# A change to a kernel

A Trainium2 kernel in Tile. Each change is traced through the code before it is run; then its result is given, and at the end why.

## The inputs

From the reference program:

~~~python
D_MODEL = 1024
BATCH = 1
SEQ = 512
DEPTH = 1
DEC_BATCH = 8
DEC_SEQ = 4
PAST_LEN = 256
PAGE_SIZE = 128
A_GROUPS = ((128, 1), (512, 4), (2048, 16))
A_HEADS_PER_GROUP = 4
A_HEADS = 12
A_HEAD_DIM = 128
A_WIDTH = A_HEADS * A_HEAD_DIM
A_OUT = A_HEADS_PER_GROUP * A_HEAD_DIM
A_BLOCK = 128
G_HEADS = 8
G_DK = 128
G_DV = 128
G_QK = G_HEADS * G_DK
G_V = G_HEADS * G_DV
G_CONV_CH = 2 * G_QK + G_V
G_CONV = 4
G_CHUNK = 64
N_BRANCH = 2
D_FF = 2816
NORM_EPS = 1e-6
IN_SIZES = (A_WIDTH, A_WIDTH, A_WIDTH, G_CONV_CH, G_V, G_HEADS, G_HEADS, N_BRANCH * D_MODEL)
IN_WIDTH = 3 * A_WIDTH + G_CONV_CH + G_V + 2 * G_HEADS + N_BRANCH * D_MODEL
kernel_name = 'hybrid_dilated_attn_gated_deltanet_step'
_drawn_inputs = setup_inputs
def setup_inputs(seed: int = 0) -> dict:
    key = jax.random.key(seed)
    ks = jax.random.split(key, 24)
    f32 = jnp.float32
    nrm = lambda k, shape, scale: jax.random.normal(k, shape, f32) * scale
    gain = lambda k, shape: 1.0 + 0.02 * jax.random.normal(k, shape, f32)
    wins = [min(w, PAST_LEN) for (w, _) in A_GROUPS]
    kv_shape = lambda wb: (DEPTH, DEC_BATCH, wb, 2, A_HEADS_PER_GROUP, A_HEAD_DIM)
    dt = jnp.exp(jax.random.uniform(ks[14], (DEPTH, G_HEADS), f32, math.log(1e-3), math.log(0.1)))
    return {
        'x_prompt': nrm(ks[0], (BATCH, SEQ, D_MODEL), 1.0),
        'x_sample': nrm(ks[1], (DEC_BATCH, DEC_SEQ, D_MODEL), 1.0),
        'cache_kv_w128': nrm(ks[2], kv_shape(wins[0]), 1.0),
        'cache_kv_w512': nrm(ks[3], kv_shape(wins[1]), 1.0),
        'cache_kv_w2048': nrm(ks[4], kv_shape(wins[2]), 1.0),
        'state_conv': nrm(ks[5], (DEPTH, DEC_BATCH, G_CONV - 1, G_CONV_CH), 1.0),
        'state_ssm': nrm(ks[6], (DEPTH, DEC_BATCH, G_HEADS, G_DK, G_DV), 0.1),
        'norm_ffn1': gain(ks[7], (DEPTH, D_MODEL)),
        'w_ffn1_gu': nrm(ks[8], (DEPTH, D_MODEL, 2 * D_FF), D_MODEL ** -0.5),
        'w_ffn1_down': nrm(ks[9], (DEPTH, D_FF, D_MODEL), D_FF ** -0.5),
        'norm_mix': gain(ks[10], (DEPTH, D_MODEL)),
        'w_in': nrm(ks[11], (DEPTH, D_MODEL, IN_WIDTH), D_MODEL ** -0.5),
        'conv_w': nrm(ks[12], (DEPTH, G_CONV, G_CONV_CH), G_CONV ** -0.5),
        'gdn_a_log': jnp.log(jax.random.uniform(ks[13], (DEPTH, G_HEADS), f32, 1.0, 16.0)),
        'gdn_dt_bias': dt + jnp.log(-jnp.expm1(-dt)),
        'gdn_norm': gain(ks[15], (DEPTH, G_DV)),
        'w_proj_a': nrm(ks[16], (DEPTH, A_OUT, D_MODEL), A_OUT ** -0.5),
        'w_proj_b': nrm(ks[17], (DEPTH, G_V, D_MODEL), G_V ** -0.5),
        'w_out': nrm(ks[18], (DEPTH, D_MODEL, D_MODEL), D_MODEL ** -0.5),
        'norm_ffn2': gain(ks[19], (DEPTH, D_MODEL)),
        'w_ffn2_gu': nrm(ks[20], (DEPTH, D_MODEL, 2 * D_FF), D_MODEL ** -0.5),
        'w_ffn2_down': nrm(ks[21], (DEPTH, D_FF, D_MODEL), D_FF ** -0.5),
        'norm_out': gain(ks[22], (D_MODEL,)),
    }
def setup_inputs(seed=0):
    import zlib
    import numpy as np
    out = dict(_drawn_inputs(seed))
    spreads = {}
    factors = {'norm_ffn1': 4.404,
     'gdn_norm': 47.125,
     'norm_ffn2': 7.503,
     'norm_out': 7.927,
     'cache_kv_w128': 6.884,
     'cache_kv_w512': 3.975,
     'cache_kv_w2048': 3.232}
    for name, (base, spread) in spreads.items():
        noise = np.random.default_rng([zlib.crc32(name.encode()), seed]).standard_normal(out[name].shape)
        drawn = base * np.exp(spread * noise) if base else spread * noise
        out[name] = __import__('jax').numpy.asarray(drawn.astype(out[name].dtype))
    for name, factor in factors.items():
        out[name] = (out[name] * factor).astype(out[name].dtype)
    return out
~~~

## The kernel

This version passes the check below. Parts that the changes do not touch are left out, as marked.

~~~python
import math
from contextlib import ExitStack
import ml_dtypes
import numpy as np
import concourse.bass as bass
import concourse.tile as tile
from concourse import mybir
F32 = mybir.dt.float32
F32R = mybir.dt.float32r
I32 = mybir.dt.int32
AF = mybir.ActivationFunctionType
ALU = mybir.AluOpType
AX = mybir.AxisListType
P = 128
DM = 1024
KT = 8
NPR = 512
NSA = 32
NT = 544
NH = 272
FT = 22
FB = 11
EPS = 1e-6
NEG = -1.0e30
SCALE = 128.0 ** -0.5
SLOPES = [2.0 ** (-8.0 * (i + 1) / 12.0) for i in range(12)]
DIL = (1, 4, 16)
GRP = 4
CHUNK = 8
RING = 4096
C_KA, C_VA, C_QKV, C_Z, C_B, C_A, C_GATE = 1536, 3072, 4608, 7680, 8704, 8712, 8720
CFG = dict(S=62, S2=4, G=4, G2=8, RAW=2, U3=3, H=10, HM=4, LA=4, LAG=3.0, SLACK=0.0, BANKS=3, PRE=4, LOV=("pa", "pb"), CV=0, WARM=6, W2=2, DUE=2, RES=0, RQ="gpsimd")
MIX_ORDER = [("p", 0), ("a", 0), ("p", 1), ("a", 1), ("p", 2), ("p", 3), ("a", 2), ("a", 3)]
MIX_ORDER += [("z", n) for n in range(6)] + [("t", 0), ("t", 1)] + [("z", n) for n in (6, 7)]
class Meter:
    def __init__(self, nc):
        self.t = dict.fromkeys(("vector", "scalar", "gpsimd", "tensor", "sync", "dma"), 0.0)
        self.ready, self.used = {}, {}
        self.step_end = 0.0
        for n in ("vector", "scalar", "gpsimd", "tensor", "sync"):
            setattr(self, n, Metered(self, getattr(nc, n), n))
    def note(self, eng, op, args, kw):
        outs = [kw[k] for k in ("out", "accum_out") if isinstance(kw.get(k), bass.AP)]
        ins = [v for k, v in kw.items() if k not in ("out", "accum_out") and isinstance(v, bass.AP)]
        pos = [a for a in args if isinstance(a, bass.AP)]
        if "out" in kw:
            ins += pos
        else:
            outs, ins = pos[:1] + outs, ins + pos[1:]
        n = max(math.prod(a.shape[1:]) for a in (outs + ins if eng == "vector" else outs))
        psum = any(a.space == bass.MemoryType.PSUM for a in ins)
        name = lambda a: a.tensor.name
        z = (0.0, eng)
        hold = [self.used.get(name(a), z) for a in outs]
        if op == "dma_start":
            hold = [d for d in hold if d[1] != eng]
        dep = max(d + self.lag(e, eng) for d, e in [self.ready.get(name(a), z) for a in ins] + hold)
        t0 = max(self.t[eng], dep)
        if op == "dma_start":
            self.t[eng] = t0 + (0.53 if eng == "sync" else 1.0)
# ... lines 61 to 83 left out
    def lag(src, dst):
        if src == dst:
            return {"vector": 0.13, "gpsimd": 0.06}.get(src, 0.0)
        if src == "tensor":
            return 0.2
        return 0.25 if dst == "tensor" else 0.14
    def when(self, a):
        return self.ready[a.tensor.name][0] + 0.25
class Metered:
    def __init__(self, meter, eng, name):
        self.meter, self.eng, self.name = meter, eng, name
    def __getattr__(self, op):
        f = getattr(self.eng, op)
        def call(*args, **kw):
            r = f(*args, **kw)
            self.meter.note(self.name, op, args, kw)
            return r
        return call
class Plan:
    def __init__(self):
        self.tiles = []
        self.ids = {}
    def tid(self, mat, k, c0):
        key = (mat, k, c0)
        if key not in self.ids:
            self.ids[key] = len(self.tiles)
            self.tiles.append(key)
        return self.ids[key]
    def col(self, mat, ks, c0):
        return [self.tid(mat, k, c0) for k in ks]
def stagger(n, tail, head=0):
    out = [(i, h) for h in range(2) for i in range(head)]
    for i in range(head, n - tail):
        out += [(i, 0), (i, 1)]
    out += [(i, h) for h in range(2) for i in range(n - tail, n)]
    return out
def make_plan():
    pl = Plan()
    units = []
    def ffn(which):
        gu, dn = f"w_ffn{which}_gu", f"w_ffn{which}_down"
        for b in range(2):
            order = stagger(FB, 0, 2 if b == 0 else 0) if (which, b) != (1, 0) else stagger(FB, 2, 2)
            for f, h in order:
                f += b * FB
                units.append(("g", which, f, h, pl.col(gu, range(KT), f * P)))
                units.append(("u", which, f, h, pl.col(gu, range(KT), (FT + f) * P)))
            for n, h in stagger(KT, 0 if b == 0 else 2 if which == 1 else 4):
                units.append(("d", which, b, n, h, pl.col(dn, range(b * FB, b * FB + FB), n * P)))
    def gates(n):
        for ab in range(2):
            for h in range(2):
                units.append(("gate", n, ab, h, pl.col("w_in", range(KT), C_GATE + ab * 1024 + n * P)))
# ... lines 137 to 155 left out
    for n0 in range(0, 8, 2):
        for n in (n0, n0 + 1):
            if ("t", n) not in MIX_ORDER:
                gates(n)
        for n, h in stagger(2, 2 if n0 == 6 else 0):
            units.append(("pa", n0 + n, h, pl.col("w_proj_a", range(4), (n0 + n) * P)))
            units.append(("pb", n0 + n, h, pl.col("w_proj_b", range(8), (n0 + n) * P)))
    for n, h in stagger(8, 2, 2):
        units.append(("wo", n, h, pl.col("w_out", range(8), n * P)))
    ffn(2)
    return pl, units
def consts():
    i = np.arange(P)
    ident = np.eye(P, dtype=np.float32)
    tri = (i[:, None] <= i[None, :]).astype(np.float32)
    negm = np.where(i[:, None] <= i[None, :], 0.0, NEG).astype(np.float32)
    blk4 = i // 4
    same = blk4[:, None] == blk4[None, :]
    tri_s = (same & (i[:, None] <= i[None, :])).astype(np.float32)
    neg_s = np.where(same & (i[:, None] <= i[None, :]), 0.0, NEG).astype(np.float32)
    ones_s = same.astype(np.float32)
    hb = (blk4[:, None] == np.arange(32)[None, :]).astype(np.float32)
    mb = ((i // 4 % 8)[:, None] == np.arange(8)[None, :]).astype(np.float32)
    mh = ((i // 32)[:, None] == np.arange(4)[None, :]).astype(np.float32)
    b32 = i // 32
    m1 = ((b32[:, None] % 2 == 1) & (b32[None, :] == b32[:, None] - 1)).astype(np.float32)
    m2 = ((i[:, None] >= 64) & (i[None, :] < 64)).astype(np.float32)
    one = np.ones((P, P), np.float32)
    nn = i[:, None] - i[None, :]
    t0 = [np.where(nn <= 0, -(nn + 128.0), NEG).astype(np.float32), np.where(nn >= 0, -1.0 * nn, NEG).astype(np.float32)]
    t1 = np.where(nn >= 0, -4.0 * nn, NEG).astype(np.float32)
    t2 = np.where((nn >= 0) & (nn % 4 == 0), -4.0 * nn, NEG).astype(np.float32)
    row = np.arange(P)
    b, s = row // 4 % 8, row % 4
# ... lines 190 to 195 left out
    nb, ns = np.arange(32) // 4, np.arange(32) % 4
    okb = nb[None, :] == b[:, None]
    n0 = np.where(okb & (ns[None, :] <= s[:, None]), -(s[:, None] - ns[None, :]), NEG)
    n1 = np.where(okb & (ns[None, :] == s[:, None]), 0.0, NEG)
    ts = np.concatenate([s0, s1, s2, n0, n1, n1], 1).astype(np.float32)
    cs = np.array([[SLOPES[4 * g + r // 32] / SCALE for g in range(3)] for r in row], np.float32)
    mats = np.concatenate([ident, tri, negm, tri_s, neg_s, ones_s, m1, m2, one, hb, mb, mh, cs], 1)
    at = np.concatenate(t0 + [t1, t2, ts], 1)
    eye32 = np.repeat(np.eye(32, dtype=np.float32).reshape(4, 256), 32, 0)
    return np.ascontiguousarray(mats), at.astype(ml_dtypes.bfloat16), np.ascontiguousarray(eye32)
def layer(tc, A):
    nc = tc.nc
    pl, units = make_plan()
    with ExitStack() as ctx:
        ctx.enter_context(tc.manual_schedule())
        cp = ctx.enter_context(tc.tile_pool(name="cp", bufs=1))
        sp = ctx.enter_context(tc.tile_pool(name="sp", bufs=1))
        pp = ctx.enter_context(tc.tile_pool(name="pp", bufs=1, space=bass.MemoryType.PSUM))
        dp = ctx.enter_context(tc.tile_pool(name="dp", bufs=1, space=bass.MemoryType.DRAM))
        b = Builder(tc, nc, A, pl, units, cp, sp, pp, dp)
        b.build()
        b.phase.close()
class Builder:
    def __init__(self, tc, nc, A, pl, units, cp, sp, pp, dp):
        self.tc, self.nc, self.A, self.pl, self.units = tc, Meter(nc), A, pl, units
        self.cp, self.sp, self.pp, self.dp = cp, sp, pp, dp
        self.uid = 0
        self.groups = {}
        self.raws = {}
        self.next_group = 0
        self.next_raw = 0
        self.side = []
        self.due, self.rings = {}, {}
        self.last = False
        self.busy = set()
        self.nps = 0
        self.in_mix = False
        self.plan_groups()
        self.live = 0
        self.banks = []
        self.phase = ExitStack()
        self.enter_phase("f1")
    def room(self, keeps):
        return max([v for v in self.rest.values() if keeps or v < 16], default=0)
    def need(self, n, keeps=False, room=None, spare=0):
        while self.live + n + (self.room(keeps) if room is None else room) + spare > CFG["S"]:
            yield "w"
        self.live += n
    def until(self, ok):
        k = 0
        while not ok():
            assert k < 20000 and self.side, self.stuck()
            self.force()
            k += 1
    def reserve(self, n):
        self.until(lambda: self.live + n + self.room(True) <= CFG["S"])
        self.live += n
    def free(self, n):
        self.live -= n
    def enter_phase(self, name):
        self.phase.close()
        self.phase = ExitStack()
        self.mp = self.phase.enter_context(self.tc.tile_pool(name=name, bufs=1))
    def nm(self, s):
        self.uid += 1
        return f"{s}_{self.uid}"
    def S(self, shape=(P, NT), dt=F32, name="s"):
        return self.sp.tile(list(shape), dt, tag="S", name=self.nm(name), bufs=CFG["S"])
    def S2(self, i, shape=(P, NT), dt=F32, name="s2"):
        return self.T(shape, dt, "S2", CFG["S2"], name) if i < CFG["S2"] else self.S(shape, dt, name)
    def ring(self, tag, bufs, t):
        names = self.rings.setdefault((id(self.phase), tag), [])
        names.append(t.tensor.name)
        if len(names) > bufs and names[-1 - bufs] in self.nc.used:
            self.nc.used[names[-1]] = self.nc.used[names[-1 - bufs]]
        return t
    def T(self, shape, dt=F32, tag="tiny", bufs=8, name=None):
        return self.ring(tag, bufs, self.mp.tile(list(shape), dt, tag=tag, name=self.nm(name or tag), bufs=bufs))
    def H(self, dt=F32):
        return self.T([P, NH], dt, "H", CFG["HM"] if self.in_mix else CFG["H"])
    def M(self, shape, dt=F32, name="m"):
        n = self.nm(name)
        return self.mp.tile(list(shape), dt, tag=n, name=n)
    def M4(self, name, shape, dt=F32):
        return self.T(shape, dt, name, 1)
    def U3(self, shape, dt=F32, name="u3"):
        return self.T(shape, dt, "U3", CFG["U3"], name)
    def C(self, shape, dt=F32, name="c"):
        n = self.nm(name)
        return self.cp.tile(list(shape), dt, tag=n, name=n)
    def mm_ps(self):
        self.nps += 1
        if not self.in_mix and self.nps % 8 > 2:
            return self.sd_ps()
        return self.ring("mm", 3, self.pp.tile([P, 512], F32, tag="mm", name=self.nm("mm"), bufs=3))
    def sd_ps(self):
        t = self.ring("sd", 5, self.pp.tile([P, 512], F32, tag="sd", name=self.nm("sd"), bufs=5))
        self.banks.append(t.tensor.name)
        return t
    def D(self, shape, name="d"):
        n = self.nm(name)
        return self.dp.tile(list(shape), F32, tag=n, name=n)
    def tt(self, out, a, b, op, eng=None):
        return (eng or self.nc.vector).tensor_tensor(out, a, b, op=op)
    def ts(self, out, a, s1, s2, op0, op1=None, eng=None):
        kw = {} if op1 is None else {"op1": op1}
        return (eng or self.nc.vector).tensor_scalar(out, a, s1, s2, op0=op0, **kw)
    def stt(self, out, a, s, b, op0, op1, eng=None):
        return (eng or self.nc.vector).scalar_tensor_tensor(out, a, s, b, op0=op0, op1=op1)
    def dma(self, out, a):
        return self.nc.sync.dma_start(out, a)
    def act(self, out, a, f, **kw):
        return self.nc.scalar.activation(out, a, f, **kw)
    def mm(self, out, lhsT, rhs, start=True, stop=True):
        return self.nc.tensor.matmul(out, lhsT, rhs, start=start, stop=stop)
    def tr(self, out, a):
        n = a.shape[0]
        return self.nc.tensor.transpose(out, a, self.ident[:n, :n])
    def rsqrt(self, out, v, tmp, steps):
        oi, vi = out.bitcast(I32), v.bitcast(I32)
        self.ts(oi, vi, 1, None, ALU.logical_shift_right)
        self.ts(oi, oi, -1, 0x5F1FFFF9, ALU.mult, ALU.add)
        for k in range(steps):
            a, b = (-0.703952253, 0.703952253 * 2.38924456) if k == 0 else (-0.5, 1.5)
            self.tt(tmp, out, out, ALU.mult)
            self.stt(tmp, tmp, a, v, ALU.mult, ALU.mult)
            self.stt(out, tmp, b, out, ALU.add, ALU.mult)
    def load_raw(self, upto):
        nch = self.A["in_W_dram"].shape[0]
        while self.next_raw <= min(upto, nch - 1):
            c = self.next_raw
            pool, tag, bufs = self.sp, "raw", CFG["RAW"]
            if c % 3 == 2 and not self.in_mix and c * CHUNK // GRP not in self.resident:
                pool, tag, bufs = self.mp, "raw2", 1
            r = self.ring(tag, bufs, pool.tile([P, CHUNK * P], F32, tag=tag, name=self.nm("raw"), bufs=bufs))
            getattr(self.nc, CFG["RQ"] if self.in_mix else "sync").dma_start(r, self.A["in_W_dram"][c])
            self.raws[c] = r
            self.next_raw += 1
    def plan_groups(self):
        self.last_use, self.resident = {}, set()
        first_pa = next(i for i, u in enumerate(self.units) if u[0] == "pa")
        first_ba = next(i for i, u in enumerate(self.units) if u[0] == "ba")
        for i, u in enumerate(self.units):
            for t in u[-1]:
                self.last_use[t // GRP] = i
                if first_ba <= i < first_pa:
                    self.resident.add(t // GRP)
        self.held = {"G": [], "G2": []}
    def split_next(self, ui):
        k = self.next_group
        c = k * GRP // CHUNK
        for tag, bufs in (("G2", CFG["G2"]), ("G", CFG["G"])):
            if tag == "G2" and (k in self.resident or self.in_mix):
                continue
            self.held[tag] = [g for g in self.held[tag] if self.last_use[g] >= ui]
            if len(self.held[tag]) < bufs:
                break
        else:
            return False
        self.held[tag].append(k)
        self.load_raw(c)
        o = (k * GRP % CHUNK) * P
        src = self.raws[c][:, o:o + GRP * P]
        pool = self.mp if tag == "G2" else self.sp
        t = self.ring(tag, bufs, pool.tile([P, 2, GRP * P], F32R, tag=tag, name=self.nm("G"), bufs=bufs))
        self.act(t[:, 0, :], src, AF.Copy)
        pool = self.in_mix and self.units[ui][0] not in CFG["LOV"]
        self.tt(t[:, 1, :], src, t[:, 0, :], ALU.subtract, self.nc.gpsimd if pool else None)
        self.groups[k] = t
        self.next_group += 1
        if self.next_group * GRP % CHUNK == 0:
            self.load_raw(c + CFG["RAW"] + (0 if self.in_mix else 1))
        return True
    def w(self, i):
        t = self.groups[i // GRP]
        o = (i % GRP) * P
        return t[:, 0, o:o + P], t[:, 1, o:o + P]
    def prefetch(self, ui):
        last = max(self.units[ui][-1]) // GRP
        while self.next_group <= last:
            ok = self.split_next(ui)
            assert ok, ("weights", ui, self.units[ui][0], self.held)
        ng = -(-len(self.pl.tiles) // GRP)
        while self.next_group <= min(last + CFG["LA"], ng - 1):
            if not self.split_next(ui):
                break
    def split(self, hi, lo, src, eng=None):
        self.act(hi, src, AF.Copy)
        self.tt(lo, src, hi, ALU.subtract, eng)
    def build(self):
        nc, A = self.nc, self.A
        self.x = [self.S(name="x") for _ in range(KT)]
        vec = self.C([P, A["in_vec_dram"].shape[1]], name="vec")
        mats = self.C([P, A["in_mats_dram"].shape[1]], name="mats")
        warm = self.H()
        nc.gpsimd.memset(warm, 0.0)
        self.act(warm[:, 0:1], warm[:, 1:2], AF.Square)
        nc.sync.dma_start(vec, A["in_vec_dram"])
        def load_x(h, ns):
            s = self.sl(h)
            for n in ns:
                (nc.gpsimd if n in (1, 3) and h == 0 else nc.sync).dma_start(self.x[n][:, s], A["in_x_dram"][:, n, s])
        load_x(0, range(4))
        self.load_raw(0)
        load_x(0, range(4, KT))
        self.load_raw(2)
        load_x(1, range(4))
        self.load_raw(2)
        ps = self.sd_ps()
        for _ in range(CFG["WARM"]):
            self.mm(ps[:, :NH], warm[:, 0:P], warm)
        names = ["ident", "tri", "negm", "tri_s", "neg_s", "ones_s", "m1", "m2", "ones"]
        for k, n in enumerate(names):
            setattr(self, n, mats[:, k * P:(k + 1) * P])
        o = len(names) * P
        self.hb, self.mb, self.mh, self.cs = (mats[:, o:o + 32], mats[:, o + 32:o + 40],
                                              mats[:, o + 40:o + 44], mats[:, o + 44:o + 47])
        self.wn = [vec[:, k * 8:(k + 1) * 8] for k in range(4)]
        self.cw = vec[:, 32:128]
        self.dtb, self.alog = vec[:, 128:162], vec[:, 162:196]
        self.gn = vec[:, 196:197]
        self.acc, self.r = [None, None], [None, None]
        self.xn = [(self.S(dt=F32R, name="xh"), self.S(dt=F32R, name="xl")) for _ in range(KT)]
        for n in range(KT):
            self.xw_tile(n, 0, 0)
            if n == 3:
                self.split_next(0)
                load_x(1, range(4, KT))
                nc.sync.dma_start(mats, A["in_mats_dram"])
        self.split_next(0)
        for n in range(KT):
            self.norm_acc(n, 0)
            if n == CFG["W2"]:
                self.split_next(0)
        for n in range(KT):
            self.xw_tile(n, 1, 0)
            if n == 3:
                self.split_next(0)
        for n in range(KT):
            self.norm_acc(n, 1)
        self.ts(self.cw, self.cw, 0.5, None, ALU.mult)
        self.ts(self.gn, self.gn, 0.5, None, ALU.mult)
        self.kernel_units()
    def sl(self, h):
        return slice(h * NH, (h + 1) * NH)
    def norm_acc(self, n, h):
        s = self.sl(h)
        if n == 0:
            self.acc[h] = [self.S([P, NH], name="acc")]
            self.act(self.acc[h][0], self.x[n][:, s], AF.Square)
        else:
            q = self.H()
            self.act(q, self.x[n][:, s], AF.Square)
            if self.last and n == KT - 1 and h == 1:
                self.acc[h].append(q)
            else:
                self.tt(self.acc[h][0], self.acc[h][0], q, ALU.add, self.nc.gpsimd)
        if self.last:
            self.act(self.x[n][:, s], self.x[n][:, s], AF.Copy, scale=self.wn[3][:, n:n + 1])
    def xw_tile(self, n, h, which):
        s = self.sl(h)
        if n == 0 and h == 0 and which:
            self.xn = []
        if len(self.xn) == n:
            self.xn.append((self.S(dt=F32R, name="xh"), self.S(dt=F32R, name="xl")))
        hi, lo = self.xn[n]
        w = self.wn[which][:, n:n + 1]
        self.act(hi[:, s], self.x[n][:, s], AF.Copy, scale=w)
        self.stt(lo[:, s], self.x[n][:, s], w, hi[:, s], ALU.mult, ALU.subtract)
    def norm_fin(self, h):
        ps = self.mm_ps()[:, :NH]
        acc = self.acc[h]
        for i, a in enumerate(acc):
            self.mm(ps, self.ones, a, i == 0, i == len(acc) - 1)
        self.acc[h] = None
        v, t = self.H(), self.H()
        self.r[h] = self.sp.tile([P, NH], F32, tag="r", name=self.nm("r"), bufs=2)
        self.ts(v, ps, 1.0 / DM, EPS, ALU.mult, ALU.add)
        self.rsqrt(self.r[h], v, t, 2)
        if self.last:
            self.store_y(h)
    def store_y(self, h):
        s = self.sl(h)
        for n in range(KT):
            f = self.H()
            self.tt(f, self.x[n][:, s], self.R(h), ALU.mult, self.nc.gpsimd if n % 3 == 2 else None)
            (self.nc.scalar if n % 2 and h else self.nc.sync).dma_start(self.A["out_y"][:, n, s], f)
    def unit(self, wids, rhs, h, w=NH):
# ... lines 484 to 494 left out
        return ps
    def spawn(self, gen, ready=0.0):
        self.side.append([gen, ready, "tensor"])
    def step(self, g):
# ... lines 499 to 505 left out
        g[1], g[2] = m.step_end, "tensor"
        if wait in ("vector", "scalar", "gpsimd"):
            g[2] = wait
        elif wait == "w":
            g[1], g[2] = m.t["tensor"] + 0.3, "w"
        elif wait is not None:
            g[1] = max(g[1], m.when(wait))
    def pump(self):
        t = self.nc.t
        for g in list(self.side):
            now, e = t["tensor"], g[2]
            lim = now + CFG["LAG"]
            if e == "tensor":
                ok = (g[1] <= now + CFG["SLACK"] and max(t["vector"], t["scalar"]) < lim and
                      sum(u > now for u in self.psum_used()) <= CFG["BANKS"])
            elif e == "w":
                ok = g[1] <= now
            else:
                ok = t[e] < lim and g[1] - 0.2 <= max(now, t[e])
            if ok:
                self.step(g)
    def psum_used(self):
        self.banks = [b for b in self.banks[-8:]]
        return [self.nc.used.get(b, (0.0, ""))[0] for b in self.banks]
    def force(self):
        g = min(self.side, key=lambda g: g[1])
        self.nc.t["tensor"] = max(self.nc.t["tensor"], g[1])
        self.side.remove(g)
        self.side.append(g)
        self.step(g)
    def stuck(self):
        return [(g[0].gi_code.co_name, g[0].gi_frame.f_lineno, g[1]) for g in self.side], self.live, self.busy, self.heads
    def drain_side(self):
        self.until(lambda: not self.side)
    def kernel_units(self):
        nu = len(self.units)
        self.h = {}
        self.gsum = {}
        pend = []
        for ui, u in enumerate(self.units):
            self.prefetch(ui)
            pend.append(getattr(self, "u_" + u[0])(*u[1:]))
            if ui == 3:
                self.norm_fin(0)
            if ui == 6:
                self.norm_fin(1)
            if ui < 3 or ui in (4, 5):
                continue
            self.run_d()
            for e in pend:
                e()
            pend = []
            self.pump()
    def run_d(self):
        for h in list(self.due):
            self.due[h] -= 1
            if self.due[h] <= 0:
                self.norm_due(h)
    def norm_due(self, h):
        if h in self.due:
            del self.due[h]
            self.norm_fin(h)
    def R(self, h):
        self.norm_due(h)
        return self.r[h]
    def u_g(self, which, f, h, wids):
        ps = self.unit(wids, self.xn, h)
        def evac():
            self.gr, self.gt = self.H(), self.H()
            self.tt(self.gr, ps, self.R(h), ALU.mult)
            self.act(self.gt, self.gr, AF.Tanh, scale=0.5)
        return evac
    def u_u(self, which, f, h, wids):
        pu, s = self.unit(wids, self.xn, h), self.sl(h)
        def evac():
            if f not in self.h:
                self.h[f] = tuple(self.S2(2 * (f % FB) + k, dt=F32R, name="hh") for k in range(2))
            hi, lo = self.h[f]
            g, t = self.gr, self.gt
            self.stt(t, t, 1.0, g, ALU.add, ALU.mult)
            self.tt(t, t, self.R(h), ALU.mult)
            self.tt(t, t, pu, ALU.mult)
            self.split(hi[:, s], lo[:, s], t)
        return evac
    def after_x(self, n, h, which):
        self.last = which == 3
        self.norm_acc(n, h)
        if which < 3:
            self.xw_tile(n, h, which)
        if n == KT - 1:
            self.due[h] = 1 if self.last else CFG["DUE"]
# ... lines 597 to 599 left out
        def evac():
            self.stt(self.x[n][:, s], ps, 0.25, self.x[n][:, s], ALU.mult, ALU.add)
            if b == 1:
                self.after_x(n, h, 1 if which == 1 else 3)
                if (n, h) == (KT - 1, 1):
                    self.h = {}
                    if which == 1:
                        self.enter_mix()
                    else:
                        self.norm_due(1)
        return evac
    def enter_mix(self):
        nc, A = self.nc, self.A
# ... lines 613 to 617 left out
        self.in_mix = True
        self.live = 16 + 1 + 2
        self.bas = self.S(name="bas")
        self.busy.add("gating")
        self.scat = self.M([P, 2, 3, P], name="scat")
        self.smp = self.M([P, 3, 4, 3, NSA], name="smp")
        self.convout = self.M([P, 24, 27], name="convout")
# ... lines 625 to 629 left out
        self.oad = self.D([4, P, NPR], "oad")
        self.hd = {}
        self.gates = {}
        self.rest, self.convs, self.turns = {}, [0, 0], [0, 0]
# ... lines 634 to 636 left out
        at = self.M([P, 1056], mybir.dt.bfloat16, name="at")
        self.dma(at, A["in_at_dram"])
        self.t0, self.t12, self.tsm = at[:, 0:256], [at[:, 256:384], at[:, 384:512]], at[:, 512:1056]
    def u_ba(self, h, wids):
        ps = self.unit(wids, self.xn, h)
        def evac():
            self.tt(self.bas[:40, self.sl(h)], ps[:40], self.R(h)[:40], ALU.mult)
            if h == 1:
                self.spawn(self.gating())
        return evac
    def u_z(self, n, h, wids):
        if h == 0:
            self.z_load(n)
            if n + 1 < 8 and n != 5:
                self.z_load(n + 1)
        ps, s = self.unit(wids, self.xn, h), self.sl(h)
        def evac():
            if h == 0:
                self.oBs.append((self.S(dt=F32R, name="oh"), self.S(dt=F32R, name="ol")))
            z, t = self.H(), self.H()
            self.tt(z, ps, self.R(h), ALU.mult)
            self.act(t, z, AF.Tanh, scale=0.5)
            self.stt(z, t, 1.0, z, ALU.add, ALU.mult)
            self.tt(z, z, self.ob[n][:, s], ALU.mult)
            hi, lo = self.oBs[n]
            self.split(hi[:, s], lo[:, s], z)
            if h == 1:
                del self.ob[n]
                self.free(1)
        return evac
    def z_load(self, n):
        if n in self.ob:
            return
        self.until(lambda: {n // 2, ("s", n // 4)} <= self.heads)
        self.reserve(3)
        self.ob[n] = t = self.S(name="ob")
        self.dma(t[:, :NPR], self.od[n])
        self.dma(t[:, NPR:NT], self.ods[n // 4, :, (n % 4) * 32:(n % 4) * 32 + 32])
# ... lines 675 to 693 left out
    def u_gdn(self, hd, t, h, wids):
        nc = self.nc
        ps = self.unit(wids, self.xn, h)
        def evac():
            ct = t * 8 + hd
            if h == 0:
                self.until(lambda: self.convs[1] - self.convs[0] < 2 + CFG["CV"])
                self.U = self.U3([P, 571], name="U")
                U = self.U
                nc.vector.memset(U[:, 0:3], 0.0)
                us = U[:, 515:571].rearrange("p (b s) -> p b s", s=7)
                nc.vector.tensor_copy(us[:, :, 0:3], self.convout[:, ct, 3:27].rearrange("p (b s) -> p b s", s=3))
                self.tt(U[:, 3:275], ps, self.R(h), ALU.mult)
                return
            U = self.U
            us = U[:, 515:571].rearrange("p (b s) -> p b s", s=7)
            self.tt(U[:, 275:515], ps[:, :240], self.R(h)[:, :240], ALU.mult)
            b4 = lambda a: a.rearrange("p (b s) -> p b s", s=4)
            self.tt(us[:, :, 3:7], b4(ps[:, 240:272]), b4(self.R(h)[:, 240:272]), ALU.mult)
            self.spawn(self.conv(U, hd, t, self.convs[1]))
            self.convs[1] += 1
        return evac
    def conv(self, U, hd, t, turn):
# ... lines 717 to 734 left out
        tsm = th[:, 515:571].rearrange("p (b s) -> p b s", s=7)[:, :, 0:4]
        hg, hh = divmod(hd, 4)
        o = self.scat[:, hg, t, hh * 32:hh * 32 + 32].rearrange("p (b s) -> p b s", s=4)
        e = self.hd.setdefault(hd, {})
        yield "vector"
        if t < 2:
# ... lines 741 to 750 left out
        self.convs[0] += 1
        if t == 2:
            if hd % 2 == 1:
                self.rest[hd - 1] = 16
                self.spawn(self.gdn_pair(hd - 1))
            if hd % 4 == 3:
                self.spawn(self.gdn_sample(hd // 4))
    def gating(self):
        nc, A = self.nc, self.A
        bas = self.bas
        sd = self.D([16, NSA], "basd")
        self.dma(sd[0:8], bas[0:8, NPR:NT])
        self.dma(sd[8:16], bas[32:40, NPR:NT])
        ps = self.sd_ps()
        for c in range(4):
            self.tr(ps[:, c * 40:c * 40 + 40], bas[:40, c * P:(c + 1) * P])
        LB, LA = self.M([P, 34], name="LB"), self.M([P, 34], name="LA")
        v = ps[:, :160].rearrange("p (c h) -> p h c", c=4)
        nc.vector.tensor_copy(LB[:, :32].rearrange("p (h c) -> p h c", c=4), v[:, 0:8, :])
        nc.vector.tensor_copy(LA[:, :32].rearrange("p (h c) -> p h c", c=4), v[:, 32:40, :])
        bas = self.bas = None
        self.free(1)
        sf = sd.rearrange("h t -> (h t)")
        for k, L in ((0, LB), (1, LA)):
            self.dma(L[:, 32:34], sf[k * 256:(k + 1) * 256].rearrange("(g r) -> r g", g=2))
        yield LA
        c34 = lambda n: self.M([P, 34], name=n)
        self.beta = c34("beta")
        self.act(self.beta, LB, AF.Tanh, scale=0.5)
# ... lines 780 to 827 left out
    def bcast_rows(self, out, r0, n):
        src = self.gtd[r0:r0 + n, :].rearrange("a b -> (a b)").rearrange("(o f) -> o f", o=1)
        self.dma(out, src.to_broadcast([P, n * P]))
# ... lines 831 to 843 left out
    def gdn_pair(self, h0):
        nc, A = self.nc, self.A
        H = [h0, h0 + 1]
# ... lines 847 to 850 left out
        R = {}
        while "gating" in self.busy:
            yield "w"
        yield from self.need(10, room=max(6, self.room(False)))
# ... lines 855 to 889 left out
        B, AT = {}, {}
# ... lines 891 to 932 left out
        yield from self.need(6, room=0)
        self.rest[h0] = 0
        Y = {}
# ... lines 936 to 941 left out
        yield Y[H[1]]
        blk = lambda a: a.rearrange("p c (b t f) -> p c b t f", t=2, f=32)
        ev, odd = lambda a: blk(a)[:, :, :, 0, :], lambda a: blk(a)[:, :, :, 1, :]
        pc = lambda ps, i: ps[:, i * 256:i * 256 + 256].rearrange("p (c b f) -> p c b f", c=4, f=32)
        X, Pm = {}, {}
        for h in H:
            X[h], Pm[h] = self.S([P, 4, P], name="X"), self.S([P, 4, P], name="Pm")
            pg.memset(Pm[h], 0.0)
            nc.vector.transpose(X[h].rearrange("p c f -> p (c f)"), Y[h].rearrange("p c f -> p (c f)"))
        yield
        ps = self.sd_ps()
        for i, h in enumerate(H):
            for c in range(4):
                self.mm(pc(ps, i)[:, c], B[h][:, c, :], ev(X[h])[:, c])
            self.tt(ev(Pm[h]), pc(ps, i), ev(self.m1.unsqueeze(1).to_broadcast([P, 4, P])), ALU.mult)
        yield
        ps = self.sd_ps()
        for i, h in enumerate(H):
            for c in range(4):
                self.mm(pc(ps, i)[:, c], Pm[h][:, c, :], odd(Y[h])[:, c])
            self.tt(odd(Y[h]), odd(Y[h]), pc(ps, i), ALU.subtract)
            nc.vector.transpose(X[h][32:64, :, 0:32], Y[h][0:32, :, 32:64])
        yield
        ps = self.sd_ps()
        lo, up = slice(0, 64), slice(64, P)
        q8 = lambda a: a.rearrange("p (i c f) -> p i c f", i=2, f=64)
        for i, h in enumerate(H):
            for c in range(4):
                self.mm(q8(ps[up])[:, i, c], B[h][:, c, up], X[h][:, c, lo])
        X = Pm = None
        Q = self.S([P, 512], name="Q")
        self.act(Q[up], ps[up], AF.Copy)
        yield
        ps = self.sd_ps()
        for i, h in enumerate(H):
            for c in range(4):
                self.mm(q8(ps[lo])[:, i, c], q8(Q[up])[:, i, c], Y[h][up, c, up])
            self.tt(Y[h][lo, :, up], Y[h][lo, :, up], q8(ps[lo])[:, i], ALU.subtract)
        yield
        Q = None
        self.busy.discard("lev")
        self.free(6)
        o = vk
        os = self.T([P, 8], F32, "os", 2)
# ... lines 986 to 1022 left out
        yield from self.need(2, room=0)
# ... lines 1024 to 1043 left out
    def head_norm(self, os, rq, k):
        v, r, t = (self.T([P, 16], F32, "nrm", 16)[:, :k] for _ in range(3))
        self.ts(v, os[:, :k], 1.0 / P, EPS, ALU.mult, ALU.add)
        self.rsqrt(r, v, t, 3)
        f = self.T([P, 8], F32, "nrmk", 16)[:, :k]
        self.tt(f, r, rq, ALU.mult)
        return f
    def gdn_sample(self, hg):
        nc, A = self.nc, self.A
# ... lines 1053 to 1059 left out
        R = self.T([P, P], F32, "sR", 1)
# ... lines 1061 to 1081 left out
        BA = self.T([P, 2, P], F32, "sBA", 1)
# ... lines 1083 to 1086 left out
        def load(b):
            t = self.S([P, 4, P], name="st")
            self.dma(t.rearrange("p a b -> p (a b)"), A["in_ssm_dram"][hg, b])
            return t
        yield from self.need(5, spare=CFG["RES"])
# ... lines 1092 to 1166 left out
        nc, A = self.nc, self.A
        ps = self.unit(wids, self.xn, h)
        def evac():
            if h == 0:
                self.until(lambda: self.turns[1] - self.turns[0] < 2)
                self.av = self.S([P, 4, P], name="av")
            lo, w = (0, NH) if h == 0 else (NH, 240)
            r = self.R(h)[:, :w]
            if g == 0:
                self.tt(self.av.rearrange("p a b -> p (a b)")[:, lo:lo + w], ps[:, :w], r, ALU.mult)
            else:
                rn = lambda a: a.rearrange("p (n r) -> p r n", r=4)
                self.tt(self.av[:, :, lo // 4:(lo + w) // 4], rn(ps[:, :w]), rn(r), ALU.mult)
            if h == 0:
                return
            self.tt(self.smp[:, t, j, g, :], ps[:, 240:272], self.R(h)[:, 240:272], ALU.mult)
            hd = 4 * g + j
            av = self.av
            if t < 2:
                self.dma(self.qd[j, t, g].rearrange("p (r n) -> p r n", r=4), av)
            else:
                no = self.turns[1]
                self.turns[1] += 1
                def turn():
                    while self.turns[0] < no:
                        yield "w"
                    pt, vn = self.sd_ps(), self.S([P, NPR], name="vn")
                    for c in range(4):
                        self.tr(pt[:, c * P:(c + 1) * P], av[:, c, :])
                    self.act(vn, pt, AF.Copy)
                    self.dma(self.qd[j, 2, g], vn)
                    self.turns[0] += 1
                    if g == 2:
                        self.spawn(self.attn_slot(j))
                        self.spawn(self.attn_sample(j))
                self.spawn(turn(), self.nc.when(av))
            if t:
                self.dma(A["out_kv"][t - 1, hd].rearrange("p (r n) -> p r n", r=4), av)
            if (j, g, t) == (3, 2, 2):
                self.dma(A["out_conv"], self.convout)
                self.dma(A["out_smp"], self.smp.rearrange("p t j g k -> p (t j g k)"))
                self.spawn(self.fin_a())
        return evac
    def attn_slot(self, j):
        nc = self.nc
        pg = nc.gpsimd
        yield from self.need(9, spare=CFG["RES"])
        def load(t, g):
            a = self.S([P, NPR], name="qkv")
            self.dma(a, self.qd[j, t, g])
            return a
# ... lines 1218 to 1255 left out
        X = self.T([P, 2, 2, 2, 4], F32, "ast", 2)
# ... lines 1257 to 1276 left out
        nm, f = (self.T([P, 2, 4], F32, "ast1", 2) for _ in range(2))
# ... lines 1278 to 1294 left out
        def turn(blocks):
            ps, pT = self.sd_ps(), self.S([P, 4, P], name="pT")
            for n, (s, e, u) in enumerate(blocks):
                self.tr(ps[:, bl(n)], s[:, e, bl(u)])
            n = len(blocks) * P
            self.act(pT.rearrange("p a b -> p (a b)")[:, :n], ps[:, :n], AF.Copy)
            return pT
        order = [(i, kt) for i in range(4) for kt in (i - 1, i) if kt >= 0]
        at = lambda i, kt: (s0[i // 2], i % 2, 1 - i + kt)
# ... lines 1304 to 1328 left out
        nc, A = self.nc, self.A
# ... lines 1330 to 1337 left out
        def load():
            if todo:
                kv, g, i = todo.pop(0)
                t = self.S([P, 512], name="cache")
                self.dma(t, A[f"in_{kv}c{g}_dram"][j, i])
                q.append(t)
# ... lines 1344 to 1356 left out
        pa = self.sd_ps()
# ... lines 1358 to 1367 left out
        pb = self.sd_ps()
# ... lines 1369 to 1431 left out
    def u_gate(self, n, ab, h, wids):
        ps = self.unit(wids, self.xn, h)
        def evac():
            if h == 0:
                if self.in_mix:
                    self.reserve(1)
                self.gates[n, ab] = self.S(name="gate")
            t = self.gates[n, ab][:, self.sl(h)]
            self.tt(t, ps, self.R(h), ALU.mult)
            self.act(t, t, AF.Tanh, scale=0.5)
        return evac
    def u_pa(self, n, h, wids):
        if (n, h) == (0, 0):
            self.drain_side()
            self.enter_phase("f2")
            self.in_mix = False
            self.m = []
        ps = self.unit(wids, self.oAs, h)
        def evac():
            t = self.gates[n, 0][:, self.sl(h)]
            self.stt(t, t, 1.0, ps, ALU.add, ALU.mult)
        return evac
# ... lines 1454 to 1456 left out
        def evac():
            t, t2 = self.gates[n, 0][:, s], self.gates[n, 1][:, s]
            if h == 1:
                del self.gates[n, 0], self.gates[n, 1]
            self.stt(t2, t2, 1.0, ps, ALU.add, ALU.mult)
            self.tt(t, t, t2, ALU.add)
            if h == 0:
                self.m.append(tuple(self.S2(2 * n + k, dt=F32R, name="mh") for k in range(2)))
            hi, lo = self.m[n]
            self.split(hi[:, s], lo[:, s], t)
            if (n, h) == (7, 1):
                self.xn = self.oAs = self.oBs = None
                self.x = [self.S(name="x") for _ in range(KT)]
                for i in range(KT):
                    self.dma(self.x[i], self.xd[:, i, :])
        return evac
    def u_wo(self, n, h, wids):
        s = self.sl(h)
        ps = self.unit(wids, self.m, h)
        def evac():
            self.stt(self.x[n][:, s], ps, 0.5, self.x[n][:, s], ALU.mult, ALU.add)
            self.after_x(n, h, 2)
        return evac
def device_inputs(inp):
# ... lines 1481 to 1487 left out
    W = np.zeros((nch, P, CHUNK, P), np.float32)
    mats = {n: np.asarray(inp[n])[0] for n in
            ("w_ffn1_gu", "w_ffn1_down", "w_in", "w_proj_a", "w_proj_b", "w_out", "w_ffn2_gu", "w_ffn2_down")}
# ... lines 1491 to 1510 left out
    cs = np.asarray(inp["state_conv"])[0]
# ... lines 1512 to 1525 left out
OUTS = {
# ... lines 1527 to 1548 left out
def kernel(**inputs):
# ... lines 1550 to 1553 left out
    A = {n: nc.dram_tensor(n, a.shape, mybir.dt.from_np(a.dtype), kind="ExternalInput").ap() for n, a in arrays.items()}
    for i, (n, s) in enumerate(OUTS.items()):
        A[n] = nc.dram_tensor(f"out_{i}_dram", s, F32, kind="ExternalOutput").ap()
# ... lines 1557 to 1562 left out
~~~

## The check

Each version is built for the chip and then run in the instruction-level simulator with its race detector on. The run must end, and the outputs must be finite and agree with the reference within bounds. A version can fail by a data race, a semaphore race, a deadlock, NaN or inf, wrong values, a read of memory that it has not written, or a refusal by the build. The simulator fills memory that was never written with NaN and refuses most reads of bytes that still belong to an earlier tile. Tile gives a tile its slot at its first write; tiles of one tag take their slots in the order in which the code first writes them, while other ready work may be reordered; a deadlock over slots is found when the kernel is built. The race detector takes semaphore waits and drains, with what follows from them, as order. Queue order serves between TensorE's matmuls and transposes, except in the row-tile case below; on another engine it does not order a compute instruction's write after an earlier compute instruction's read, whatever the distance. It also counts as data races, when nothing orders them, two engines on one PSUM bank and 32-partition quadrant, reads included; two matmuls from different row tiles of one tiling mode into one bank and quadrant; and two Pool instructions in which different Q7 cores both read or both write the same 16 partitions, the cores being counted from each operand's start partition. A wait on an engine's compute instruction covers its earlier compute instructions. Most reads of SBUF or PSUM bytes last written under another tensor's name are refused, padding included.

## Change 1, to the kernel above

~~~diff
--- before.py
+++ after.py
@@ -29,7 +29,7 @@
 CHUNK = 8
 RING = 4096
 C_KA, C_VA, C_QKV, C_Z, C_B, C_A, C_GATE = 1536, 3072, 4608, 7680, 8704, 8712, 8720
-CFG = dict(S=62, S2=4, G=4, G2=8, RAW=2, U3=3, H=10, HM=4, LA=4, LAG=3.0, SLACK=0.0, BANKS=3, PRE=4, LOV=("pa", "pb"), CV=0, WARM=6, W2=2, DUE=2, RES=0, RQ="gpsimd")
+CFG = dict(S=62, S2=4, G=4, G2=8, RAW=2, U3=3, H=10, HM=4, LA=4, LAG=3.0, SLACK=0.0, BANKS=3, PRE=4, LOV=("pa", "pb"), CV=0, WARM=6, DUE=2, RES=0, RQ="gpsimd")
 MIX_ORDER = [("p", 0), ("a", 0), ("p", 1), ("a", 1), ("p", 2), ("p", 3), ("a", 2), ("a", 3)]
 MIX_ORDER += [("z", n) for n in range(6)] + [("t", 0), ("t", 1)] + [("z", n) for n in (6, 7)]
 class Meter:
@@ -179,7 +179,6 @@
     mh = ((i // 32)[:, None] == np.arange(4)[None, :]).astype(np.float32)
     b32 = i // 32
     m1 = ((b32[:, None] % 2 == 1) & (b32[None, :] == b32[:, None] - 1)).astype(np.float32)
-    m2 = ((i[:, None] >= 64) & (i[None, :] < 64)).astype(np.float32)
     one = np.ones((P, P), np.float32)
     nn = i[:, None] - i[None, :]
     t0 = [np.where(nn <= 0, -(nn + 128.0), NEG).astype(np.float32), np.where(nn >= 0, -1.0 * nn, NEG).astype(np.float32)]
@@ -199,7 +198,7 @@
     n1 = np.where(okb & (ns[None, :] == s[:, None]), 0.0, NEG)
     ts = np.concatenate([s0, s1, s2, n0, n1, n1], 1).astype(np.float32)
     cs = np.array([[SLOPES[4 * g + r // 32] / SCALE for g in range(3)] for r in row], np.float32)
-    mats = np.concatenate([ident, tri, negm, tri_s, neg_s, ones_s, m1, m2, one, hb, mb, mh, cs], 1)
+    mats = np.concatenate([ident, tri, negm, tri_s, neg_s, ones_s, m1, one, hb, mb, mh, cs], 1)
     at = np.concatenate(t0 + [t1, t2, ts], 1)
     eye32 = np.repeat(np.eye(32, dtype=np.float32).reshape(4, 256), 32, 0)
     return np.ascontiguousarray(mats), at.astype(ml_dtypes.bfloat16), np.ascontiguousarray(eye32)
@@ -341,7 +340,7 @@
                 if first_ba <= i < first_pa:
                     self.resident.add(t // GRP)
         self.held = {"G": [], "G2": []}
-    def split_next(self, ui):
+    def split_next(self, ui, pool=None):
         k = self.next_group
         c = k * GRP // CHUNK
         for tag, bufs in (("G2", CFG["G2"]), ("G", CFG["G"])):
@@ -356,10 +355,11 @@
         self.load_raw(c)
         o = (k * GRP % CHUNK) * P
         src = self.raws[c][:, o:o + GRP * P]
-        pool = self.mp if tag == "G2" else self.sp
-        t = self.ring(tag, bufs, pool.tile([P, 2, GRP * P], F32R, tag=tag, name=self.nm("G"), bufs=bufs))
+        mem = self.mp if tag == "G2" else self.sp
+        t = self.ring(tag, bufs, mem.tile([P, 2, GRP * P], F32R, tag=tag, name=self.nm("G"), bufs=bufs))
         self.act(t[:, 0, :], src, AF.Copy)
-        pool = self.in_mix and self.units[ui][0] not in CFG["LOV"]
+        if pool is None:
+            pool = self.in_mix and self.units[ui][0] not in CFG["LOV"]
         self.tt(t[:, 1, :], src, t[:, 0, :], ALU.subtract, self.nc.gpsimd if pool else None)
         self.groups[k] = t
         self.next_group += 1
@@ -394,7 +394,7 @@
         def load_x(h, ns):
             s = self.sl(h)
             for n in ns:
-                (nc.gpsimd if n in (1, 3) and h == 0 else nc.sync).dma_start(self.x[n][:, s], A["in_x_dram"][:, n, s])
+                (nc.gpsimd if (n, h) == (1, 0) else nc.sync).dma_start(self.x[n][:, s], A["in_x_dram"][:, n, s])
         load_x(0, range(4))
         self.load_raw(0)
         load_x(0, range(4, KT))
@@ -404,7 +404,7 @@
         ps = self.sd_ps()
         for _ in range(CFG["WARM"]):
             self.mm(ps[:, :NH], warm[:, 0:P], warm)
-        names = ["ident", "tri", "negm", "tri_s", "neg_s", "ones_s", "m1", "m2", "ones"]
+        names = ["ident", "tri", "negm", "tri_s", "neg_s", "ones_s", "m1", "ones"]
         for k, n in enumerate(names):
             setattr(self, n, mats[:, k * P:(k + 1) * P])
         o = len(names) * P
@@ -416,23 +416,19 @@
         self.gn = vec[:, 196:197]
         self.acc, self.r = [None, None], [None, None]
         self.xn = [(self.S(dt=F32R, name="xh"), self.S(dt=F32R, name="xl")) for _ in range(KT)]
-        for n in range(KT):
-            self.xw_tile(n, 0, 0)
-            if n == 3:
-                self.split_next(0)
-                load_x(1, range(4, KT))
-                nc.sync.dma_start(mats, A["in_mats_dram"])
-        self.split_next(0)
-        for n in range(KT):
-            self.norm_acc(n, 0)
-            if n == CFG["W2"]:
-                self.split_next(0)
-        for n in range(KT):
-            self.xw_tile(n, 1, 0)
-            if n == 3:
-                self.split_next(0)
-        for n in range(KT):
-            self.norm_acc(n, 1)
+        def seq(f, h, after):
+            for n in range(KT):
+                f(n, h)
+                for pool in after.get(n, ()):
+                    self.split_next(0, pool)
+        xw = lambda n, h: self.xw_tile(n, h, 0)
+        seq(xw, 0, {3: (0,), 5: (1,), 7: (0, 1)})
+        load_x(1, range(4, KT))
+        nc.sync.dma_start(mats, A["in_mats_dram"])
+        self.split_next(0, 0)
+        seq(self.norm_acc, 0, {3: (1,), 7: (0, 1)})
+        seq(xw, 1, {})
+        seq(self.norm_acc, 1, {})
         self.ts(self.cw, self.cw, 0.5, None, ALU.mult)
         self.ts(self.gn, self.gn, 0.5, None, ALU.mult)
         self.kernel_units()
@@ -545,11 +541,11 @@
         for ui, u in enumerate(self.units):
             self.prefetch(ui)
             pend.append(getattr(self, "u_" + u[0])(*u[1:]))
-            if ui == 3:
+            if ui == 5:
                 self.norm_fin(0)
             if ui == 6:
                 self.norm_fin(1)
-            if ui < 3 or ui in (4, 5):
+            if ui < 6:
                 continue
             self.run_d()
             for e in pend:
@@ -642,7 +638,7 @@
         def evac():
             self.tt(self.bas[:40, self.sl(h)], ps[:40], self.R(h)[:40], ALU.mult)
             if h == 1:
-                self.spawn(self.gating())
+                self.spawn(self.gating(), self.nc.when(self.bas))
         return evac
     def u_z(self, n, h, wids):
         if h == 0:
@@ -754,7 +750,7 @@
                 self.rest[hd - 1] = 16
                 self.spawn(self.gdn_pair(hd - 1))
             if hd % 4 == 3:
-                self.spawn(self.gdn_sample(hd // 4))
+                self.spawn(self.gdn_sample(hd // 4), self.nc.when(self.scat))
     def gating(self):
         nc, A = self.nc, self.A
         bas = self.bas
@@ -953,12 +949,14 @@
         for i, h in enumerate(H):
             for c in range(4):
                 self.mm(pc(ps, i)[:, c], B[h][:, c, :], ev(X[h])[:, c])
+        for i, h in enumerate(H):
             self.tt(ev(Pm[h]), pc(ps, i), ev(self.m1.unsqueeze(1).to_broadcast([P, 4, P])), ALU.mult)
         yield
         ps = self.sd_ps()
         for i, h in enumerate(H):
             for c in range(4):
                 self.mm(pc(ps, i)[:, c], Pm[h][:, c, :], odd(Y[h])[:, c])
+        for i, h in enumerate(H):
             self.tt(odd(Y[h]), odd(Y[h]), pc(ps, i), ALU.subtract)
             nc.vector.transpose(X[h][32:64, :, 0:32], Y[h][0:32, :, 32:64])
         yield
@@ -976,6 +974,7 @@
         for i, h in enumerate(H):
             for c in range(4):
                 self.mm(q8(ps[lo])[:, i, c], q8(Q[up])[:, i, c], Y[h][up, c, up])
+        for i, h in enumerate(H):
             self.tt(Y[h][lo, :, up], Y[h][lo, :, up], q8(ps[lo])[:, i], ALU.subtract)
         yield
         Q = None
~~~

### Trace

1. The hunks in order.
 - `CFG` loses `W2`.
 - `m2` leaves `consts`, `mats` and `names`, so the `mats` columns after `m1` shift by 128.
 - `split_next` gains `pool`, and the memory pool there is renamed `mem` (tags G, G2).
 - The load of x tile 3, half 0, moves from the gpsimd queue to sync.
 - The start-up loops become `seq`, with more early splits.
 - `kernel_units` moves `norm_fin(0)` from ui 3 to ui 5, and the first evacuations from ui 3 to ui 6 (PSUM tags mm, sd; SBUF tag H).
 - Two `spawn` calls gain ready times from `bas` and `scat`.
 - Three loops in `gdn_pair` are split into a matmul loop and an evacuation loop.

2. `W2`: its one printed reader, `if n == CFG["W2"]`, leaves with it. Closed for the printed lines.

3. Does `mats` still match its views? There are eight names: ident, tri, negm, tri_s, neg_s, ones_s, m1, ones. The concatenation holds the same eight in that order, then hb, mb, mh, cs. `o = len(names) * P` becomes 1024, exactly where hb now starts. The tile width comes from `A["in_mats_dram"].shape[1]`. No printed line reads `self.m2`; the omitted ones cannot be judged.

4. Can the early splits overrun slots? `seq(xw, 0, {3: (0,), 5: (1,), 7: (0, 1)})` makes groups 0 to 3, the single call makes group 4, and `{3: (1,), 7: (0, 1)}` makes groups 5 to 7. That is eight groups at ui 0. G2 has 8 slots, and its test `len < bufs` sees 7 held before group 7, so it passes (or G takes the overflow). For ui 0, `prefetch` wants groups up to 1 + 4 = 5, all of which exist.
 Raw chunks: after group 1, `load_raw(3)` takes chunk 0's slot, whose readers (groups 0 and 1) are already written. After group 3, chunk 4 takes chunk 1's slot. After group 5, chunk 5 takes the raw2 slot of chunk 2. After group 7, chunk 6 takes chunk 3's slot. Each reuse follows its readers, so nothing cycles.

5. Is `pool=1` legal? The subtraction then runs on GpSimd with SBUF source, SBUF hi and an SBUF F32R output. Of the memories, the Trainium skill's "GPSIMD Engine Reference" bars that engine only from PSUM. `0 is None` is false, so `pool=0` selects `None`, which is vector. Closed. `load_x(1, range(4, KT))` is still written before `seq(xw, 1, {})`, and `mats` still before `norm_fin`; both have their writer first.

6. The delayed evacuations. The first units come from `stagger(11, 2, 2)`: (0,0), (1,0), (0,1), (1,1), each giving a g and a u. So ui 0 to 3 are f0 and f1 of half 0, ui 4 and 5 are f0 of half 1, and ui 6 is g of f1, half 1. The body of `unit` is omitted, but it returns the PSUM tile that the evacuation reads. With one `mm_ps()` per unit, the rule `self.nps % 8 > 2` gives:
 - nps 1, 2 (ui 0, 1): tag mm, slots 1 and 2.
 - nps 3, 4, 5, 6 (ui 2 to 5): tag sd, after the warm-up tile. That makes five sd tiles.
 - nps 7 (`norm_fin(0)` at ui 5): sixth sd tile, taking the warm-up slot. The warm-up tile has no later accessor, so it is released.
 - nps 8 (ui 6): 8 % 8 = 0, tag mm, slot 3.
 - nps 9 (`norm_fin(1)` at ui 6): 9 % 8 = 1, tag mm, the fourth mm tile with `bufs=3`.

7. Which slot can the fourth mm tile get? ui 0's, ui 1's or ui 6's, and all three evacuations are still in `pend`. `if ui < 6: continue` skipped the loop `for e in pend: e()` on every trip so far, and at ui 6 `norm_fin(1)` stands before that loop. So the matmul `self.mm(ps, self.ones, a, ...)` must wait for a reader written later, for ui 0 this one: `self.tt(self.gr, ps, self.R(h), ALU.mult)`.

8. Could that reader simply run earlier? Its operands are ready: ui 0's sums, and `r[0]` from `norm_fin(0)`. In vector order, though, `norm_fin(1)` comes first with `self.ts(v, ps, 1.0 / DM, EPS, ...)`, which reads the ninth PSUM tile. The layer is under `manual_schedule()`, so that order is likely kept. Even with reordering allowed, `v` and `gr` are both tag H, and tiles of one tag are first written in code order: `v` of `norm_fin(1)`, then its `t`, then `gr`. So `gr` waits for `v`, `v` for the norm matmul, the matmul for an mm slot, and that slot for the read that writes `gr`. The evacuations of ui 1 and ui 6 come no earlier: the first reads `gr` results, the second is last. The ring is closed.

9. Was this ring absent before? Previously `norm_fin(0)` was nps 5 at ui 3, and evacuations 0 to 3 ran at once. ui 4, 5, 6 were nps 6, 7, 8, and `norm_fin(1)` was nps 9, also the fourth mm tile, but ui 0's reader was already written. The count thus agrees with the passing version and fails only through the move.

10. Does the omitted body of `unit` matter? Seven unit results are live at ui 6. If they came directly from sd they would exceed its five slots, and two banks each would exceed eight in all. One per unit through `mm_ps` fills eight banks by total, but splits 4 against 3 on mm. No plausible allocation avoids it.

11. The spawn times. `bas` is written by a metered `tt` just before, so a ready entry is expected; the body of `note` is partly omitted. For `scat`, the writing lines in `conv` are omitted, so no claim is made.

12. The `gdn_pair` splits. Both heads' matmuls fill disjoint 256-column halves of one bank (or `i` sections of `q8`), each matmul a complete group. The Trainium skill's "PSUM — Partial Sum Buffer" says that `first_mm` clears bits and not data, so finished halves survive. The evacuations follow all the writes and read the same values; `X[h]` is overwritten in the second block after its reader in the first. Closed.

13. Weighing. Everything but `kernel_units` closes on printed lines or rests on omitted ones without a finding. The mm ring at ui 6 is independent of timing and is met while slots are assigned, before any run. The forecast is a deadlock over PSUM slots, found by the build.

Verdict before the run: it deadlocks (chance of passing: 4 in 100).

### Result

The version deadlocked.

~~~text
DeadlockException: Deadlock detected!
Tile raw_96_533 (needed by I-534, InstDMACopy from kernel.py::98) is waiting for a slot of tag 'raw' of pool 'sp' (bufs=2); all of that tag's slots are held by raw_51_200, raw_64_299.
Tile mm_77_448 (needed by I-449, InstMatmult from kernel.py::98) is waiting for a slot of tag 'mm' of pool 'pp' (bufs=3); all of that tag's slots are held by mm_60_243, mm_61_268, mm_76_423.
If the tiles on a line above must be live at the same time, raise bufs= for their tag or give some of them another tag.
  line 1556, in kernel: with tile.TileContext(nc) as tc:
~~~

## Trying a fix

Step 7 found it: `mm_77` is the ninth tile, `norm_fin(1)`; `mm_60`, `mm_61` and `mm_76` are ui 0, 1 and 6, still in `pend`. The `raw_96` line follows from the stall. The repair must take and read the norm's bank before ui 6 takes the last mm slot.

~~~diff
--- before.py
+++ after.py
@@ -544,5 +544,4 @@
             if ui == 5:
                 self.norm_fin(0)
-            if ui == 6:
                 self.norm_fin(1)
             if ui < 6:
~~~

`norm_fin(1)` becomes nps 8 and takes the third mm slot; its `self.ts(v, ps, ...)` is already written when ui 6, now nps 9, needs that slot. The later tag pattern is unchanged, and all seven evacuations keep their order with both `r` tiles ready. `acc[1]` is complete before `kernel_units`. The remaining risk is a hidden fault in the mix phase, where the two new ready times alter the order of the side generators; it is moderate to small. Chance of passing: 85 in 100.

The patched version passed the check.

The run confirms the build and the simulated outputs, not behaviour on a chip, where the patched version was not run. The patch cures the fault for the check. `norm_fin(1)` gives up its place behind ui 6, whose matmuls now wait for the norm tile's read; the postponed evacuations stay. "The repair must take and read the norm's bank" first is too strong: an sd tile for the norm would also fit.

## Why change 1 failed

The deciding rules come from the check's text: a tile gets its slot at its first write, and tiles of one tag are first written in code order. Other ready work may be reordered, so outside a kept order such as that of `manual_schedule()` a reader that stands later in the code is not blocked by its place alone. Here it is blocked: the reader of ui 0 first writes `gr`, of tag H, which must follow the norm's `v` of the same tag, and `v` waits for the norm matmul. Before the change, the evacuation loop at ui 3 had already written the readers of ui 0 and 1 when `norm_fin(1)` made the fourth mm request.

On a chip. The build stops while the instructions are being ordered, so no program exists and nothing reaches a chip.

The trace in hindsight. The forecast was right. Steps 6 to 8 decided it, and step 9's older count also holds.

One step overstates: step 10's "No plausible allocation avoids it" is false. Seven unit results plus the norm tile make eight, which would fit three mm and five sd slots if the norm tile were sd, since the tile of `norm_fin(0)` is already read. The patched version also holds seven unit results at ui 6 and passes, because the norm tile comes and goes before the last of them.

Step 4's chunk walk is right up to chunk 6, but stops before the raw wait that the message prints on its first `Tile` line. Steps 6 and 10 rested on the omitted `unit`, and the tile names in the message fit one tile per unit. Steps 2, 3 and 11 left omitted lines open, and the passing run shows no fault there. The trace named no second fault, and none appeared.

To carry over. When a change postpones the evacuations of PSUM tiles, count the tiles of each tag requested before the first reader is written, norm tiles included, and compare with that tag's `bufs`; then check whether the postponed reader must follow the waiting work, because it needs a result of that work, stands behind it in a kept order, or first writes a tile of a tag that the waiting work writes first.
